# A change to a kernel

A Trainium2 kernel in raw Bass. Each change is traced through the code before it is run; then its result is given, and at the end why.

## The inputs

From the reference program:

~~~python
D_MODEL = 1024
BATCH = 1
SEQ = 512
DEPTH = 2
CHUNK = 64
Q_BLOCK = 128
EPS = 1e-6
MLA_HEADS = 6
MLA_Q_RANK = 256
MLA_KV_RANK = 128
MLA_NOPE = 64
MLA_ROPE = 32
MLA_V = 64
ROPE_THETA = 10000.0
DIFF_HEADS = 6
DIFF_QK = 32
DIFF_V = 2 * DIFF_QK
CH_HEADS = 4
CH_HD = 64
CH_LEFT = 8
CH_BAND = (CH_LEFT + 1) * CHUNK
REL_MAX = 256
N_REL = REL_MAX + CHUNK
MLA_WIDTH = MLA_HEADS * MLA_V
DIFF_WIDTH = DIFF_HEADS * DIFF_V
CH_WIDTH = CH_HEADS * CH_HD
MIX_WIDTH = MLA_WIDTH + DIFF_WIDTH + CH_WIDTH
IN_MLA = MLA_Q_RANK + MLA_KV_RANK + MLA_ROPE
IN_DIFF = 2 * DIFF_HEADS * 2 * DIFF_QK + DIFF_HEADS * DIFF_V
IN_CH = 3 * CH_WIDTH
IN_WIDTH = IN_MLA + IN_DIFF + IN_CH
D_FF = 2816
CONV_W = 3
DEPTH_2 = 1
N_HEADS_ATTN = 8
HEAD_DIM = 64
D_ATTN = N_HEADS_ATTN * HEAD_DIM
D_SSM = D_MODEL // 2
SSM_GROUP = 16
N_SSM_GROUPS = D_SSM // SSM_GROUP
SSM_STATE = 64
DT_MIN = 1e-3
DT_MAX = 1e-1
N_EXPERT_GROUPS = 4
EXPERTS_PER_GROUP = 8
TOP_K = 2
D_EXPERT = D_MODEL // 4
def setup_inputs(seed=0):
    out = dict(first_inputs(seed))
    for name, value in second_inputs(seed + 1).items():
        if name != "x":
            out[name + "_2"] = value
    return out
def setup_inputs(seed=0):
    import zlib
    import numpy as np
    out = dict(_drawn_inputs(seed))
    spreads = {}
    factors = {'mla_q_norm': 3.001,
     'mla_kv_norm': 2.957,
     'diff_norm': 3.172,
     'mla_out_norm': 2.887,
     'chunk_out_norm': 4.49,
     'norm_mix_g_2': 2.827,
     'q_norm_g_2': 7.855,
     'k_norm_g_2': 5.667,
     'ssm_A_re_2': 64.0,
     'ssm_B_im_2': 2.765,
     'ssm_C_re_2': 2.673,
     'b_router_group_2': 29.057,
     'b_router_expert_2': 8.0,
     'ssm_C_im_2': 2.835,
     'norm_ffn_g_2': 3.905}
    for name, (base, spread) in spreads.items():
        noise = np.random.default_rng([zlib.crc32(name.encode()), seed]).standard_normal(out[name].shape)
        drawn = base * np.exp(spread * noise) if base else spread * noise
        out[name] = __import__('jax').numpy.asarray(drawn.astype(out[name].dtype))
    for name, factor in factors.items():
        out[name] = (out[name] * factor).astype(out[name].dtype)
    return out
~~~

## The kernel

This version passes the check below. Parts that the changes do not touch are left out, as marked.

~~~python
import math
from contextlib import ExitStack
import concourse.bass as bass
from concourse import mybir
F32 = mybir.dt.float32
F32R = mybir.dt.float32r
I32 = mybir.dt.int32
ALU = mybir.AluOpType
ACT = mybir.ActivationFunctionType
AX_X = mybir.AxisListType.X
P = 128
T = 512
D = 1024
KD = D // P
NQ = T // P
LAYERS = 2
EPS = 1e-6
Q_RANK, KV_RANK, NOPE, ROPE, MLA_H, MLA_V = 256, 128, 64, 32, 6, 64
DIFF_H, DIFF_QK, DIFF_V = 6, 32, 64
CH_H, CH_HD, CHUNK, REL_MAX = 4, 64, 64, 256
D_FF = 2816
JF = D_FF // P
MLA_SCALE = (NOPE + ROPE) ** -0.5
DIFF_SCALE = DIFF_QK ** -0.5
CH_SCALE = CH_HD ** -0.5
# ... lines 26 to 28 left out
SLOT = 2 * KD * P
RING = 3
FEATURE_BLOCKS = 7
TOKEN_BLOCKS = 3
BLOCKS_PROJ = FEATURE_BLOCKS + TOKEN_BLOCKS
BLOCKS_MLA = 2
BLOCKS_OUT = 4
BLOCKS_FFN_IN = JF
BLOCKS_FFN_OUT = 2 * KD
BLOCK_MLA = BLOCKS_PROJ
BLOCK_OUT = BLOCK_MLA + BLOCKS_MLA
BLOCK_FFN_IN = BLOCK_OUT + BLOCKS_OUT
BLOCK_FFN_OUT = BLOCK_FFN_IN + BLOCKS_FFN_IN
LAYER_BLOCKS = BLOCK_FFN_OUT + BLOCKS_FFN_OUT
assert LAYER_BLOCKS % RING == 0
BODY = 2 * RING
SPLIT_FFN = BLOCKS_PROJ + BLOCKS_OUT
SPLIT_OUT = SPLIT_FFN + JF
SPLITS = SPLIT_OUT + BLOCKS_FFN_OUT
# ... lines 48 to 51 left out
PAR = {}
# ... lines 53 to 56 left out
    PAR[_name] = (_at, _at + _n)
    _at += _n
PAR_W = _at
CON = {}
# ... lines 61 to 81 left out
PAIR = 2 * NQ
PAIRS = HEADS // 2
assert all({PBLOCKS[t][0] for t in range(p * PAIR, p * PAIR + PAIR)} == {PBLOCKS[p * PAIR][0]} for p in range(PAIRS))
EXTRA_PROBS = 10
# ... lines 86 to 90 left out
VALUE_LAG = LAG + 2
# ... lines 92 to 101 left out
        pair, kc = divmod(t - VALUE_LAG - PAIR + 1, PAIR)
# ... lines 103 to 107 left out
def layer_outputs():
# ... lines 109 to 118 left out
    out += [(name, m) for m in range(KD) for name in ("ffn_half", "ffn_out")]
    return out
# ... lines 121 to 126 stand in the diff
    if n < FEATURE_BLOCKS:
# ... lines 128 to 150 left out
ST = SG * SN // P
# ... lines 152 to 160 left out
STEPS = NE // 2
# ... lines 162 to 189 left out
        pair, kc = divmod(t - VALUE_LAG2 - PAIR + 1, PAIR)
# ... lines 191 to 201 left out
    for pair in range(0, ST, 2):
# ... lines 203 to 217 left out
def done2(*name):
    return SECOND0 + PLACE2[name]
# ... lines 220 to 241 left out
def build(nc, a, out):
    with ExitStack() as ctx:
        def sb(name, shape, dt=F32):
            return ctx.enter_context(nc.sbuf_tensor(name, shape, dt))
        def sem(name):
            return ctx.enter_context(nc.semaphore(name))
# ... lines 248 to 256 left out
        par = sb("par", [P, PAR_W])
        con2 = sb("con2", [P, CON2_W])
        posc_i = sb("posc_i", [P, NQ], I32)
        posc = sb("posc", [P, NQ])
        lam = sb("lam", [P, 8])
        lamp = sb("lamp", [P, 2 * DIFF_QK])
        gdiff = sb("gdiff", [P, 3])
        rstd = sb("rstd", [P, 2, T])
# ... lines 265 to 269 left out
        rel = extra[:, 0:CH_H * T].rearrange("p (h t) -> p h t", h=CH_H)
        trig = extra[:, 4 * T:5 * T]
        pos_i = extra[:, 5 * T:6 * T].bitcast(I32)
        tmp = [extra[:, (2 + EXTRA_PROBS + n) * T:(3 + EXTRA_PROBS + n) * T] for n in range(4)]
# ... lines 274 to 279 left out
        work = sb("work", [P, 22 * 1024])
# ... lines 281 to 305 left out
        s5 = sb("s5", [P, 20, ST])
        s5r, s5cr, s5ci, s5nci, s5ang, s5sc, s5a, s5b, s5den, s5t = (
# ... lines 308 to 311 left out
        act_high = [act_high_first[:, n, :] for n in range(EARLY)] + [h_high[:, n, :] for n in range(KD)]
# ... lines 313 to 318 stand in the diff
        va = part(NQ * FH * FD).rearrange("p (c v) -> p c v", c=NQ)
        us = part(YT * T).rearrange("p (c t) -> p c t", c=YT)
# ... lines 321 to 359 left out
        bank = [ctx.enter_context(nc.psum_tensor(f"bank{b}", [P, T], F32)) for b in range(8)]
        def c(name, n=None):
            lo, hi = CON[name]
            return con[:, lo:hi] if n is None else con[:, lo + n:lo + n + 1]
        def c2(name, n=None):
            lo, hi = CON2[name]
            return con2[:, lo:hi] if n is None else con2[:, lo + n:lo + n + 1]
        def g(name, n):
            lo = PAR[name][0]
            return par[:, lo + n:lo + n + 1]
# ... lines 370 to 375 stand in the diff
        trig_angle = sem("trig_angle")
        trig_sin = sem("trig_sin")
        tables = sem("tables")
        squares = sem("squares")
        logs = sem("logs")
        rstd_ready = sem("rstd_ready")
        normed = sem("normed")
# ... lines 383 to 391 left out
        lam_step = sem("lam_step")
        lam_exp = sem("lam_exp")
# ... lines 394 to 407 left out
        x_added = sem("x_added")
# ... lines 409 to 421 left out
        ffn_act = sem("ffn_act")
        layer_end = sem("layer_end")
        stored = sem("stored")
        s5_step = sem("s5_step")
        s5_act = sem("s5_act")
# ... lines 427 to 495 left out
        block = ctx.enter_context(nc.Block())
# ... lines 497 to 506 stand in the diff
                else:
# ... lines 508 to 517 stand in the diff
                    load(l, FEATURE_BLOCKS + n, a["w_token"][l * TOKEN_BLOCKS + n, :, 0:w])
                load(l, BLOCK_MLA, a["w_uq"][l])
# ... lines 520 to 604 left out
        def _(pe):
            order = []
            def finish(ins, *name):
                order.append(name)
                return ins.then_inc(pe_done, 1)
# ... lines 610 to 627 stand in the diff
                    return pe.matmul(dst, low[:, at], h_high[:, k, :], start=False, stop=k == KD - 1)
                def first_two(i, n0, slot, names, b0=0):
                    pe.wait_ge(w_split, l * SPLITS + (n0 + 1))
# ... lines 631 to 779 left out
                for m in range(KD):
                    if m >= 2:
                        pe.wait_ge(x_added, l * (2 * KD) + (KD + m - 1))
                    for b, name in enumerate(("ffn_half", "ffn_out")):
                        pe.wait_ge(w_split, l * SPLITS + (SPLIT_OUT + 2 * m + b + 1))
                        low = w_low[(BLOCK_FFN_OUT + 2 * m + b) % RING]
                        for k in range(JF // 2):
# ... lines 787 to 790 left out
                            dst = bank[4 + m % 2][:]
                            pe.matmul(dst, w_high[b][:, at], act_high[kk], start=kk == 0, stop=False)
                            pe.matmul(dst, w_high[b][:, at], act_low[:, kk, :], start=False, stop=False)
                            ins = pe.matmul(dst, low[:, at], act_high[kk], start=False, stop=kk == JF - 1)
# ... lines 795 to 802 stand in the diff
            for t in range(YT):
# ... lines 804 to 810 stand in the diff
            for k in range(KD):
# ... lines 812 to 943 left out
            for m in range(KD):
# ... lines 945 to 947 left out
                for k in range(KD):
                    if m == 0:
                        pe.wait_ge(mixed, k + 1)
# ... lines 951 to 957 stand in the diff
# ... lines 958 to 1195 left out
        def _(act):
            def root(i):
# ... lines 1198 to 1231 stand in the diff
                    elif t == 3:
                        act.wait_ge(roped, l * (MLA_H + 2) + 1)
                        act.activation(stat[:, 0, 0:1], c("eps"), ACT.Copy).then_inc(feature_out, 1)
# ... lines 1235 to 1237 left out
                    else:
                        scale = 1.0 if 7 <= t < 10 or t >= 12 else (c("diff_q", t - 4) if t < 7 else CH_SCALE)
                        dst = {4: 0, 5: 1, 6: 2, 7: 3, 8: 4, 9: 5, 10: 6, 11: 7, 12: 8, 13: 9}[t]
# ... lines 1241 to 1292 left out
                for n in range(5):
                    act.wait_ge(out_logs, l * 5 + (n + 1))
                    act.activation(orst[n][:], orst[n][:], ACT.Exp, scale=-0.5).then_inc(out_rstd, 1)
                split_high(BLOCKS_PROJ + 1, 1)
# ... lines 1297 to 1309 stand in the diff
                    for s in range(2):
                        act.wait_ge(pe_done, ready + s)
                        if free is not None:
                            act.wait_ge(ffn_act, free)
                        act.activation(conv[2 * par_ + s], bank[2 * par_ + s][:], ACT.Identity,
                                       scale=conv_g(2, s, j), bias=conv_g(3, s, j)).then_inc(conv_base, 1)
# ... lines 1316 to 1318 left out
                def conv_g(tap, s, j):
                    lo = PAR["conv_w"][0] + tap * 2 * JF + s * JF
# ... lines 1321 to 1348 left out
                act_high_parts(EARLY, EARLY + KD)
# ... lines 1350 to 1368 stand in the diff
            act.wait_ge(pe_done, done2("f", 0))
            act.activation(fg[0][0:FH, :], bank[4][0:FH, :], ACT.Identity, bias=c2("b_forget")[0:FH, :]).then_inc(f_out, 1)
            for t in range(8):
                act.wait_ge(pe_done, done2("q" if t < 4 else "k", t % 4))
# ... lines 1373 to 1412 left out
            for u in range(FH * NQ):
                nk = (u % NQ + 1) * P
                act.wait_ge(maxed2, u + 1)
                act.activation(probs2[:, u % PBUF2, 0:nk], probs2[:, u % PBUF2, 0:nk], ACT.Exp, bias=stat[:, 0, u:u + 1],
                               scale=-1.0, accum_out=rsum[:, u:u + 1]).then_inc(exped2, 1)
# ... lines 1418 to 1426 left out
                   .then_inc(expert_down_in[e], 16)
# ... lines 1428 to 1436 stand in the diff
            act.wait_ge(r_step, R_EXP)
            act.activation(rt[:, 5, :, 0:EG], rt[:, 5, :, 0:EG], ACT.Exp).then_inc(r_exp, 1)
            act.activation(rs[:, 4, :], rs[:, 3, :], ACT.Exp).then_inc(r_exp, 1)
# ... lines 1440 to 1459 left out
        def _(dve):
            step = [0]
            def chain(sem_, ins, base=0):
                step[0] += 1
                ins.then_inc(sem_, 1)
                dve.wait_ge(sem_, base + step[0])
            def normalise(i, dst, gain):
                dve.wait_ge(rstd_ready, i + 1)
# ... lines 1468 to 1475 stand in the diff
            C3 = TWO_PI - C1 - C2
            MAGIC = 1.5 * 2 ** 23
            made = [0]
            def s5_do(ins):
# ... lines 1480 to 1554 stand in the diff
                    mask_and_lower(n % RING, n % 2, block_words(n), l * SPLITS + (n + 1))
# ... lines 1556 to 1561 left out
                def normalise_and_split(norm, i, gain):
                    dve.wait_ge(rstd_ready, l * 2 + (norm + 1))
                    for k in range(KD + 1):
                        if k < KD:
                            dve.scalar_tensor_tensor(h[:, k, :], x[:, k, :], gain(k), rstd[:, 1, :], ALU.mult, ALU.mult)\
                               .then_inc(normed, 1)
# ... lines 1568 to 1576 stand in the diff
                dve.tensor_tensor(lam[:, 5:6], lam[:, 4:5], g("lam_init", 0), ALU.subtract).then_inc(lam_step, 1)
                lo = PAR["diff_norm"][0]
                dve.tensor_scalar(gdiff[:], par[:, lo:lo + 3], g("one_minus_lam_init", 0), None, ALU.mult).then_inc(lam_step, 1)
                dve.wait_ge(lam_step, l * 5 + 5)
                def rope(src, dst, scale, n):
# ... lines 1582 to 1585 left out
                    dve.scalar_tensor_tensor(rope_tmp[1][64:96, :], src[96:128, :], scale, trig[96:128, :], ALU.mult, ALU.mult)\
# ... lines 1587 to 1593 stand in the diff
                dve.wait_ge(roped, l * (MLA_H + 2) + 1)
# ... lines 1595 to 1600 stand in the diff
                    dve.scalar_tensor_tensor(cqkv[:, k, :], cqkv[:, k, :], gain, tmp[2 if k < 2 else 3][:], ALU.mult, ALU.mult)\
# ... lines 1602 to 1633 left out
                def biased_minimum(u):
                    kind, hd, m, i = MAPS[u]
                    nk = (i + 1) * P
                    dve.wait_ge(pe_done, done(l, "scores", u))
                    s = bank[SCORE_BANKS[u % NSB]][:, 0:nk]
# ... lines 1639 to 1644 stand in the diff
                    near, unit = {"mla": (mask_row[:, T - nk:T], -1.0), "diff": (dist[:, at:at + nk], SLOPES[hd]),
# ... lines 1646 to 1668 left out
                def split_w_out(b):
# ... lines 1670 to 1675 stand in the diff
                    dve.wait_ge(out_rstd, l * 5 + (n + 1))
# ... lines 1677 to 1685 left out
                for m in range(KD):
                    dve.wait_ge(pe_done, done(l, "w_out", m))
# ... lines 1688 to 1699 stand in the diff
                    lo = PAR["conv_w"][0] + tap * 2 * JF + s * JF
# ... lines 1701 to 1742 left out
                dve.wait_ge(pe_done, done(l, "ffn_in", JF - 1, 1))
                split_out(1)
                split_act(EARLY, EARLY + KD)
# ... lines 1746 to 1763 stand in the diff
            dve.tensor_tensor(fg[1][0:FH, :], fg[0][0:FH, :], fg[1][0:FH, :], ALU.max).then_inc(f_step, 1)
# ... lines 1765 to 1887 left out
            for m_ in range(KD):
# ... lines 1889 to 1891 left out
                dve.tensor_tensor(gates[:, m_, :], gates[:, m_, :], bank[m_ % 2][:], ALU.mult).then_inc(mix_step, 1)
                dve.wait_ge(mix_step, m_ + 1)
                dve.tensor_tensor(gates[:, m_, :], gates[:, m_, :], gates[:, KD + m_, :], ALU.add).then_inc(mixed, 1)
# ... lines 1895 to 1901 stand in the diff
                ins.then_inc(r_step, 1)
                dve.wait_ge(r_step, made[0])
# ... lines 1904 to 2026 left out
# ... lines 2027 to 2033 stand in the diff
# ... lines 2034 to 2041 left out
    L = LAYERS
# ... lines 2043 to 2055 left out
    put("inv_freq", np.tile(inv, P // half)[:, None])
    phase = np.zeros((P, 1), f)
    phase[64:96] = math.pi / 2
    put("phase", phase)
    sign = np.ones((P, 1), f)
# ... lines 2061 to 2069 left out
    par = np.zeros((L, P, PAR_W), f)
# ... lines 2071 to 2083 left out
    rel = arr("chunk_rel_bias")[:, :, np.clip(d, -(CHUNK - 1), REL_MAX) + CHUNK - 1]
# ... lines 2085 to 2094 left out
    a["w_feature"] = np.stack([tiles(w_in[l][:, feature[256 * n:256 * n + 256]], 256) for l in range(L) for n in range(FEATURE_BLOCKS)])
# ... lines 2096 to 2106 left out
    a["w_out"] = np.stack([tiles(w[:, 256 * n:256 * n + 256], 256) for w in arr("w_out") for n in range(BLOCKS_OUT)])
# ... lines 2108 to 2114 left out
    con2 = np.zeros((P, CON2_W), f)
# ... lines 2116 to 2157 left out
    def square(w, n_out):
        k = w.shape[0] // P
        t = w.reshape(k, P, -1, P).transpose(2, 1, 0, 3)
        t = t.reshape(-1, n_out, P, k, P).transpose(0, 2, 1, 3, 4)
        return list(t.reshape(t.shape[0], P, -1))
# ... lines 2163 to 2182 left out
~~~

## The check

Each version is built for the chip and then run in the instruction-level simulator with its race detector on. The run must end, and the outputs must be finite and agree with the reference within bounds. A version can fail by a data race, a semaphore race, a deadlock, NaN or inf, wrong values, a read of memory that it has not written, or a refusal by the build. The simulator fills memory that was never written with NaN and refuses most reads of bytes that still belong to an earlier tile. The race detector takes semaphore waits and drains, with what follows from them, as order. Queue order serves between TensorE's matmuls and transposes, except in the row-tile case below; on another engine it does not order a compute instruction's write after an earlier compute instruction's read, whatever the distance. It also counts as data races, when nothing orders them, two engines on one PSUM bank and 32-partition quadrant, reads included; two matmuls from different row tiles of one tiling mode into one bank and quadrant; and two Pool instructions in which different Q7 cores both read or both write the same 16 partitions, the cores being counted from each operand's start partition. A wait on an engine's compute instruction covers its earlier compute instructions. Most reads of SBUF or PSUM bytes last written under another tensor's name are refused, padding included.

## Change 1, to the kernel above

~~~diff
--- before.py
+++ after.py
@@ -121,6 +121,14 @@
 LAYER_OUT = layer_outputs()
 PER_LAYER = len(LAYER_OUT)
 PLACE = {name: n + 1 for n, name in enumerate(LAYER_OUT)}
+SQUARES_AT = (0, KD, 2 * KD, 3 * KD, 4 * KD, 6 * KD)
+SUMS_AT = (0, 0, KD - 2, 2 * (KD - 2), 3 * (KD - 2), 5 * (KD - 2))
+FINAL, FFN2 = 2 * LAYERS, 2 * LAYERS + 1
+X_PARTS = 4
+def squares_at(i, k, part=0):
+    return SQUARES_AT[i] + ((2 * k + part) if i == FINAL else k) + 1
+def sums_at(i, k, part=0):
+    return SUMS_AT[i] + ((2 * (k - 1) + part) if i == FINAL else k - 1) + 1
 def done(l, *name):
     return l * PER_LAYER + (PER_LAYER + PLACE[name])
 def last_use(n):
@@ -313,6 +321,15 @@
         act_high += [h_low[:, n, :] for n in range(KD)] + [act_high_last[:]]
         act_part = [work[:, (JF + 6 + n) * T:(JF + 7 + n) * T] for n in range(EARLY)] + [h_part[:, n, :] for n in range(KD)]
         act_part += [h[:, n, :] for n in range(KD)] + [conv[0]]
+        sum_tiles = [work[:, (JF + 1 + n) * T:(JF + 2 + n) * T] for n in range(5)]
+        table_tmp = [work[:, (41 + n) * T:(42 + n) * T] for n in range(3)]
+        both_gains = s5[:, 17, 0:KD]
+        def square_tiles(i, part=0):
+            if i == FFN2:
+                return h[:, 0, :], (h[:, 1, :], h[:, 2, :])
+            if part:
+                return rstd[:, 0, :], (sum_tiles[3], sum_tiles[4])
+            return sum_tiles[0], (sum_tiles[1], sum_tiles[2])
         used[0] = 0
         qa = part(FH * T).rearrange("p (h t) -> p h t", h=FH)
         ka = part(FH * T).rearrange("p (h t) -> p h t", h=FH)
@@ -370,6 +387,12 @@
         pe_done = sem("pe_done")
         x_in = sem("x_in")
         con_in = sem("con_in")
+        con2_in = sem("con2_in")
+        rel_in = sem("rel_in")
+        summed = sem("summed")
+        final_log = sem("final_log")
+        final_act = sem("final_act")
+        final_step = sem("final_step")
         pos_in = sem("pos_in")
         par_in = sem("par_in")
         arrived = [sem(f"arrived{s}") for s in range(RING)]
@@ -497,10 +520,11 @@
         @block.sync
         def _(sp):
             sp.dma_start(con[:], a["con"]).then_inc(con_in, 16)
-            sp.dma_start(con2[:], a["con2"]).then_inc(con_in, 16)
             sp.dma_start(pos_i[:], a["pos"].to_broadcast([P, T])).then_inc(pos_in, 16)
             sp.dma_start(posc_i[:], a["posc"]).then_inc(pos_in, 16)
-            sp.dma_start(x[:], a["x"]).then_inc(x_in, 16)
+            for n in range(X_PARTS):
+                k = KD // X_PARTS
+                sp.dma_start(x[:, n * k:(n + 1) * k, :], a["x"][:, n * k:(n + 1) * k, :]).then_inc(x_in, 16)
             def load(l, n, src):
                 if n >= RING:
                     sp.wait_ge(pe_done, done(l, *last_use(n - RING)))
@@ -508,10 +532,15 @@
                     sp.wait_ge(pe_done, done(l, *last_use(n - RING + LAYER_BLOCKS)) - PER_LAYER)
                 sp.dma_start(ring[n % RING][:, 0:block_words(n)], src).then_inc(arrived[n % RING], 16)
             for l in range(LAYERS):
-                sp.wait_ge(layer_end, l + 1)
+                if l:
+                    sp.wait_ge(ffn_act, l * JF)
                 sp.dma_start(par[:], a["par"][l]).then_inc(par_in, 16)
-                sp.dma_start(rel[:], a["rel"][l]).then_inc(par_in, 16)
-                for n in range(FEATURE_BLOCKS):
+                for n in range(RING):
+                    load(l, n, a["w_feature"][l * FEATURE_BLOCKS + n])
+                if l == 0:
+                    sp.dma_start(con2[:], a["con2"]).then_inc(con2_in, 16)
+                sp.dma_start(rel[:], a["rel"][l]).then_inc(rel_in, 16)
+                for n in range(RING, FEATURE_BLOCKS):
                     load(l, n, a["w_feature"][l * FEATURE_BLOCKS + n])
                 for n in range(TOKEN_BLOCKS):
                     w = block_words(FEATURE_BLOCKS + n)
@@ -610,18 +639,22 @@
             def weights(l, n):
                 pe.wait_ge(arrived[n % RING], l * (LAYER_BLOCKS // RING * 16) + 16 * (n // RING + 1))
                 return ring[n % RING]
-            def norm_sum(i, dst, *name):
-                for k in range(KD):
-                    pe.wait_ge(squares, i * KD + (k + 1))
-                    ins = pe.matmul(dst[:], c("ones"), h[:, k, :], start=k == 0, stop=k == KD - 1)
-                if name:
-                    finish(ins, *name)
+            def norm_sum(i, dst, *name, part=0):
+                acc, pair = square_tiles(i, part)
+                pe.wait_ge(summed, sums_at(i, KD - 2, part))
+                pe.matmul(dst[:], c("ones"), acc, start=True, stop=False)
+                pe.wait_ge(squares, squares_at(i, KD - 1, part))
+                finish(pe.matmul(dst[:], c("ones"), pair[(KD - 1) % 2], start=False, stop=True), *name)
+            pe.sem_inc(pe_done, PER_LAYER)
+            pe.wait_ge(con_in, 16)
+            for l in range(LAYERS):
+                if l:
+                    norm_sum(l * 2, bank[7], "norm", 0)
                 else:
-                    ins.then_inc(pe_done, 1)
-            pe.sem_inc(pe_done, PER_LAYER)
-            pe.wait_ge(con_in, 32)
-            for l in range(LAYERS):
-                norm_sum(l * 2, bank[7], "norm", 0)
+                    for k in range(KD):
+                        pe.wait_ge(squares, squares_at(0, k))
+                        ins = pe.matmul(bank[7][:], c("ones"), h[:, k, :], start=k == 0, stop=k == KD - 1)
+                    finish(ins, "norm", 0)
                 def three(dst, high, low, at, k):
                     pe.matmul(dst, high[:, at], h_high[:, k, :], start=k == 0, stop=False)
                     pe.matmul(dst, high[:, at], h_low[:, k, :], start=False, stop=False)
@@ -795,8 +828,8 @@
                         finish(ins, name, m)
             assert order == LAYERS * LAYER_OUT
             del order[:]
-            norm_sum(2 * LAYERS, bank[7], "norm2", 0)
-            norm_sum(2 * LAYERS + 1, bank[7], "norm2", 1)
+            norm_sum(FINAL, bank[7], "norm2", 0)
+            norm_sum(FINAL, bank[6], "norm2", 1, part=1)
             def weights2(n):
                 pe.wait_ge(arrived[n % RING], RING0 + 16 * (n // RING + 1))
                 return ring[n % RING]
@@ -804,7 +837,7 @@
                 w = weights2(B2_U + t // 2)
                 for k in range(KD):
                     if t == 0:
-                        pe.wait_ge(normed, (2 * LAYERS + 1) * KD + k + 1)
+                        pe.wait_ge(normed, 2 * LAYERS * KD + k + 1)
                     ins = pe.matmul(bank[t][:], w[:, (k * 2 + t % 2) * P:(k * 2 + t % 2 + 1) * P], h[:, k, :],
                                     start=k == 0, stop=k == KD - 1)
                 finish(ins, "u", t)
@@ -951,7 +984,7 @@
                     ins = pe.matmul(bank[2 + m % 2][:], w[:, (k * 2 + m % 2) * P:(k * 2 + m % 2 + 1) * P], gates[:, k, :],
                                     start=k == 0, stop=k == KD - 1)
                 finish(ins, "w_out2", m)
-            norm_sum(2 * LAYERS + 2, bank[7], "norm2", 2)
+            norm_sum(FFN2, bank[7], "norm2", 2)
             for k in range(KD):
                 pe.wait_ge(normed, (2 * LAYERS + 2) * KD + k + 1)
                 for tc in range(NQ):
@@ -1198,34 +1231,43 @@
                 act.activation(rstd[:, 0, :], bank[7][:], ACT.Ln, scale=1.0 / D, bias=c("eps")).then_inc(logs, 1)
                 act.wait_ge(logs, i + 1)
                 act.activation(rstd[:, 1, :], rstd[:, 0, :], ACT.Exp, scale=-0.5).then_inc(rstd_ready, 1)
-            act.wait_ge(con_in, 32)
-            act.activation(s5[:, 15, :], c2("log_dt"), ACT.Exp).then_inc(s5_act, 1)
-            act.wait_ge(s5_step, 2)
-            act.activation(s5r, s5a[:, 0, :], ACT.Exp).then_inc(s5_act, 1)
-            act.wait_ge(s5_step, S5_ANGLE)
-            act.activation(s5sc, s5ang, ACT.Sin).then_inc(s5_act, 1)
-            act.wait_ge(trig_angle, 12)
-            act.activation(trig[:], tmp[0][:], ACT.Sin).then_inc(trig_sin, 1)
-            act.wait_ge(x_in, 16)
+            def square(i, k, part=0):
+                acc, pair = square_tiles(i, part)
+                if k >= 3:
+                    act.wait_ge(summed, sums_at(i, k - 2, part))
+                act.activation(pair[k % 2] if k else acc, x[:, k, :], ACT.Square, scale=c("final_norm", k) if part else 1.0)\
+                   .then_inc(squares, 1)
             act.preload_act_table_set("natural_log_exp_and_others")
+            act.wait_ge(con_in, 16)
+            for k in range(KD):
+                act.wait_ge(x_in, 16 * (k * X_PARTS // KD + 1))
+                act.activation(h[:, k, :], x[:, k, :], ACT.Square).then_inc(squares, 1)
             for l in range(LAYERS):
-                for k in range(KD):
-                    if k == 0:
-                        act.wait_ge(layer_end, l + 1)
-                    act.activation(h[:, k, :], x[:, k, :], ACT.Square).then_inc(squares, 1)
                 def split_high(n, par_, words=SLOT):
                     act.wait_ge(w_lowered, n + (l * SPLITS + 1))
                     act.activation(w_high[par_][:, 0:words], w_part[par_][:, 0:words], ACT.Copy).then_inc(w_split, 1)
-                split_high(0, 0)
                 act.wait_ge(pe_done, done(l, "norm", 0))
                 root(l * 2)
-                act.wait_ge(lam_step, l * 5 + 2)
-                act.activation(lam[:, 2:4], lam[:, 0:2], ACT.Exp).then_inc(lam_exp, 1)
+                if l == 0:
+                    split_high(0, 0)
                 split_high(1, 1)
                 for k in range(KD):
                     act.wait_ge(h_lowered, l * (3 * KD) + (k + 1))
                     act.activation(h_high[:, k, :], h_part[:, k, :], ACT.Copy).then_inc(h_split, 1)
+                act.wait_ge(lam_step, l * 5 + 2)
+                act.activation(lam[:, 2:4], lam[:, 0:2], ACT.Exp).then_inc(lam_exp, 1)
+                if l == 0:
+                    act.wait_ge(con2_in, 16)
+                    act.activation(s5[:, 15, :], c2("log_dt"), ACT.Exp).then_inc(s5_act, 1)
                 for t in range(14):
+                    if l == 0 and t == 3:
+                        act.wait_ge(s5_step, 2)
+                        act.activation(s5r, s5a[:, 0, :], ACT.Exp).then_inc(s5_act, 1)
+                        act.wait_ge(s5_step, S5_ANGLE)
+                        act.activation(s5sc, s5ang, ACT.Sin).then_inc(s5_act, 1)
+                        act.wait_ge(trig_angle, 12)
+                        act.activation(trig[:], table_tmp[0][:], ACT.Sin).then_inc(trig_sin, 1)
+                        act.preload_act_table_set("natural_log_exp_and_others")
                     act.wait_ge(pe_done, done(l, "feature", t))
                     if t < 3:
                         act.activation(cqkv[:, t, :], bank[t % 4][:], ACT.Copy).then_inc(feature_out, 1)
@@ -1297,13 +1339,13 @@
                 for k in range(KD):
                     act.wait_ge(h_lowered, l * (3 * KD) + (KD + k + 1))
                     act.activation(h_high[:, k, :], h_part[:, k, :], ACT.Copy).then_inc(h_split, 1)
-                for b in range(2, BLOCKS_OUT):
-                    split_high(BLOCKS_PROJ + b, b % 2)
-                act.wait_ge(pe_done, done(l, "w_out", KD - 1))
-                for k in range(KD):
-                    act.wait_ge(x_added, l * (2 * KD) + (k + 1))
-                    act.activation(h[:, k, :], x[:, k, :], ACT.Square).then_inc(squares, 1)
-                split_high(SPLIT_FFN, 0)
+                for m in range(KD):
+                    if m % 2 and m // 2 + 2 < BLOCKS_OUT:
+                        split_high(BLOCKS_PROJ + m // 2 + 2, m // 2 % 2)
+                    act.wait_ge(x_added, l * (2 * KD) + (m + 1))
+                    square(l * 2 + 1, m)
+                    if m == 5:
+                        split_high(SPLIT_FFN, 0)
                 act.wait_ge(pe_done, done(l, "norm", 1))
                 root(l * 2 + 1)
                 def conv_tap(j, par_, ready, free):
@@ -1350,19 +1392,27 @@
                 silu(1, l * (2 * JF) + 2 * JF)
                 act_high_parts(EARLY + KD, JF)
                 act.preload_act_table_set("natural_log_exp_and_others")
-                for n in range(2, BLOCKS_FFN_OUT):
-                    split_high(SPLIT_OUT + n, n % 2, words)
-            def squares_of_x():
-                for k in range(KD):
-                    act.activation(h[:, k, :], x[:, k, :], ACT.Square).then_inc(squares, 1)
-            act.wait_ge(x_added, LAYERS * 2 * KD)
-            squares_of_x()
+                for m in range(KD):
+                    if m + 1 < KD:
+                        split_high(SPLIT_OUT + 2 * m + 2, 0, words)
+                        split_high(SPLIT_OUT + 2 * m + 3, 1, words)
+                    elif l + 1 < LAYERS:
+                        split_high(SPLITS, 0)
+                    act.wait_ge(x_added, l * (2 * KD) + (KD + m + 1))
+                    if l + 1 < LAYERS:
+                        square(l * 2 + 2, m)
+                    else:
+                        square(FINAL, m)
+                        square(FINAL, m, part=1)
             act.wait_ge(pe_done, done2("norm2", 0))
-            root(2 * LAYERS)
-            act.wait_ge(normed, (2 * LAYERS + 1) * KD)
-            squares_of_x()
-            act.wait_ge(pe_done, done2("norm2", 1))
-            root(2 * LAYERS + 1)
+            act.activation(sum_tiles[0], bank[7][:], ACT.Ln, scale=1.0 / D, bias=c("eps")).then_inc(final_log, 1)
+            act.wait_ge(final_log, 1)
+            act.activation(sum_tiles[1], sum_tiles[0], ACT.Exp, scale=-1.0).then_inc(final_act, 1)
+            act.activation(rstd[:, 1, :], sum_tiles[0], ACT.Exp, scale=-0.5).then_inc(final_act, 1)
+            act.wait_ge(final_step, 1)
+            act.activation(sum_tiles[1], sum_tiles[2], ACT.Ln, scale=1.0 / D, bias=c("eps")).then_inc(final_log, 1)
+            act.wait_ge(final_log, 2)
+            act.activation(sum_tiles[3], sum_tiles[1], ACT.Exp, scale=-0.5).then_inc(final_act, 1)
             for t in range(YT):
                 act.wait_ge(pe_done, done2("u", t))
                 act.activation(us[:, t, :], bank[t][:], ACT.Copy).then_inc(u_out, 1)
@@ -1428,9 +1478,9 @@
             act.wait_ge(pe_done, done2("pattn", KD - 1))
             for k in range(KD):
                 act.wait_ge(x_added2, k + 1)
-                act.activation(h[:, k, :], x[:, k, :], ACT.Square).then_inc(squares, 1)
+                square(FFN2, k)
             act.wait_ge(pe_done, done2("norm2", 2))
-            root(2 * LAYERS + 2)
+            root(2 * LAYERS)
             for n in range(2 * NQ):
                 act.wait_ge(pe_done, done2("ht", n))
                 act.activation(ht[n // 2][:, n % 2 * T:(n % 2 + 1) * T], bank[4 + n % 4][:], ACT.Copy).then_inc(turned_out, 1)
@@ -1468,8 +1518,14 @@
                 for k in range(KD):
                     dve.scalar_tensor_tensor(dst[:, k, :], x[:, k, :], gain(k), rstd[:, 1, :], ALU.mult, ALU.mult)\
                        .then_inc(normed, 1)
+            def add_square(i, k, part=0):
+                acc, pair = square_tiles(i, part)
+                dve.wait_ge(squares, squares_at(i, k, part))
+                if k >= 2:
+                    dve.wait_ge(summed, sums_at(i, k - 1, part))
+                dve.tensor_tensor(acc, acc, pair[k % 2], ALU.add).then_inc(summed, 1)
             dve.wait_ge(pos_in, 32)
-            dve.wait_ge(con_in, 32)
+            dve.wait_ge(con_in, 16)
             TWO_PI = 2 * math.pi
             C1 = 6.28125
             C2 = 0.0019350051879882812
@@ -1480,75 +1536,71 @@
                 made[0] += 1
                 ins.then_inc(s5_step, 1)
                 dve.wait_ge(s5_step, made[0])
-            dve.wait_ge(s5_act, 1)
-            th, thc = s5ang[:, 0, :], s5ang[:, 1, :]
-            s5_do(dve.tensor_tensor(th, c2("a_im"), s5[:, 15, :], ALU.mult))
-            s5_do(dve.tensor_tensor(s5a[:, 0, :], c2("a_re"), s5[:, 15, :], ALU.mult))
-            s5_do(dve.tensor_scalar(thc, th, 1.0 / TWO_PI, MAGIC, ALU.mult, ALU.add))
-            s5_do(dve.tensor_scalar(thc, thc, MAGIC, None, ALU.subtract))
+            def s5_angles():
+                dve.wait_ge(s5_act, 1)
+                th, thc = s5ang[:, 0, :], s5ang[:, 1, :]
+                s5_do(dve.tensor_tensor(th, c2("a_im"), s5[:, 15, :], ALU.mult))
+                s5_do(dve.tensor_tensor(s5a[:, 0, :], c2("a_re"), s5[:, 15, :], ALU.mult))
+                s5_do(dve.tensor_scalar(thc, th, 1.0 / TWO_PI, MAGIC, ALU.mult, ALU.add))
+                s5_do(dve.tensor_scalar(thc, thc, MAGIC, None, ALU.subtract))
+                for cc in (C1, C2, C3):
+                    s5_do(dve.scalar_tensor_tensor(th, thc, -cc, th, ALU.mult, ALU.add))
+                s5_do(dve.tensor_scalar(thc, th, math.pi / 2, None, ALU.add))
+                s5_do(dve.tensor_scalar(s5den, thc, math.pi, -TWO_PI, ALU.is_gt, ALU.mult))
+                s5_do(dve.tensor_tensor(thc, thc, s5den, ALU.add))
+                s5_do(dve.tensor_scalar(s5ang, s5ang, 3.1415925, -3.1415925, ALU.min, ALU.max))
+                assert made[0] == S5_ANGLE
+            dve.memset(lam[:, 6:7], 0.0).then_inc(layer_end, 1)
+            chain(trig_angle, dve.tensor_copy(table_tmp[1][:], pos_i[:]))
+            chain(trig_angle, dve.tensor_scalar(table_tmp[0][:], table_tmp[1][:], c("inv_freq"), None, ALU.mult))
+            chain(trig_angle, dve.tensor_scalar(table_tmp[2][:], table_tmp[0][:], 1.0 / TWO_PI, MAGIC, ALU.mult, ALU.add))
+            chain(trig_angle, dve.tensor_scalar(table_tmp[2][:], table_tmp[2][:], MAGIC, None, ALU.subtract))
             for cc in (C1, C2, C3):
-                s5_do(dve.scalar_tensor_tensor(th, thc, -cc, th, ALU.mult, ALU.add))
-            s5_do(dve.tensor_scalar(thc, th, math.pi / 2, None, ALU.add))
-            s5_do(dve.tensor_scalar(s5den, thc, math.pi, -TWO_PI, ALU.is_gt, ALU.mult))
-            s5_do(dve.tensor_tensor(thc, thc, s5den, ALU.add))
-            s5_do(dve.tensor_scalar(s5ang, s5ang, 3.1415925, -3.1415925, ALU.min, ALU.max))
-            assert made[0] == S5_ANGLE
-            chain(trig_angle, dve.tensor_copy(tmp[1][:], pos_i[:]))
-            chain(trig_angle, dve.tensor_scalar(tmp[0][:], tmp[1][:], c("inv_freq"), None, ALU.mult))
-            chain(trig_angle, dve.tensor_scalar(tmp[2][:], tmp[0][:], 1.0 / TWO_PI, MAGIC, ALU.mult, ALU.add))
-            chain(trig_angle, dve.tensor_scalar(tmp[2][:], tmp[2][:], MAGIC, None, ALU.subtract))
-            for cc in (C1, C2, C3):
-                chain(trig_angle, dve.scalar_tensor_tensor(tmp[0][:], tmp[2][:], -cc, tmp[0][:], ALU.mult, ALU.add))
-            chain(trig_angle, dve.tensor_scalar(tmp[0][:], tmp[0][:], c("phase"), None, ALU.add))
-            chain(trig_angle, dve.tensor_scalar(tmp[2][:], tmp[0][:], math.pi, -TWO_PI, ALU.is_gt, ALU.mult))
-            chain(trig_angle, dve.tensor_tensor(tmp[0][:], tmp[0][:], tmp[2][:], ALU.add))
-            chain(trig_angle, dve.tensor_scalar(tmp[0][:], tmp[0][:], 3.1415925, -3.1415925, ALU.min, ALU.max))
+                chain(trig_angle, dve.scalar_tensor_tensor(table_tmp[0][:], table_tmp[2][:], -cc, table_tmp[0][:], ALU.mult, ALU.add))
+            chain(trig_angle, dve.tensor_scalar(table_tmp[0][:], table_tmp[0][:], c("phase"), None, ALU.add))
+            chain(trig_angle, dve.tensor_scalar(table_tmp[2][:], table_tmp[0][:], math.pi, -TWO_PI, ALU.is_gt, ALU.mult))
+            chain(trig_angle, dve.tensor_tensor(table_tmp[0][:], table_tmp[0][:], table_tmp[2][:], ALU.add))
+            chain(trig_angle, dve.tensor_scalar(table_tmp[0][:], table_tmp[0][:], 3.1415925, -3.1415925, ALU.min, ALU.max))
             chain(trig_angle, dve.tensor_copy(posc[:], posc_i[:]))
-            dve.wait_ge(trig_sin, 1)
-            chain(tables, dve.tensor_scalar(trig[:], trig[:], c("sign"), None, ALU.mult), -12)
-            dve.memset(lam[:, 6:7], 0.0).then_inc(layer_end, 1)
-            at = 0
-            for i in range(NQ):
+            def signed_sines():
+                dve.wait_ge(trig_sin, 1)
+                chain(tables, dve.tensor_scalar(trig[:], trig[:], c("sign"), None, ALU.mult), -12)
+            def distances(i):
                 nk = (i + 1) * P
+                at = P * i * (i + 1) // 2
                 seg = dist[:, at:at + nk]
-                chain(tables, dve.tensor_scalar(seg, tmp[1][:, 0:nk], posc[:, i:i + 1], None, ALU.subtract), -12)
-                chain(tables, dve.tensor_scalar(tmp[2][:, 0:nk], seg, -1.0, None, ALU.mult), -12)
-                chain(tables, dve.tensor_tensor(seg, seg, tmp[2][:, 0:nk], ALU.max), -12)
+                chain(tables, dve.tensor_scalar(seg, table_tmp[1][:, 0:nk], posc[:, i:i + 1], None, ALU.subtract), -12)
+                chain(tables, dve.tensor_scalar(table_tmp[2][:, 0:nk], seg, -1.0, None, ALU.mult), -12)
+                chain(tables, dve.tensor_tensor(seg, seg, table_tmp[2][:, 0:nk], ALU.max), -12)
                 chain(tables, dve.memset(dist[0:CHUNK, at + nk - CHUNK:at + nk], -MASKED), -12)
-                at += nk
-            dve.wait_ge(s5_act, 3)
-            s5_do(dve.tensor_tensor(s5a[:, 0, :], s5r, s5sc[:, 1, :], ALU.mult))
-            s5_do(dve.tensor_scalar(s5a[:, 0, :], s5a[:, 0, :], -1.0, None, ALU.add))
-            s5_do(dve.tensor_tensor(s5a[:, 1, :], s5r, s5sc[:, 0, :], ALU.mult))
-            s5_do(dve.tensor_tensor(s5b[:, 0, :], c2("a_re"), c2("a_re"), ALU.mult))
-            s5_do(dve.tensor_tensor(s5b[:, 1, :], c2("a_im"), c2("a_im"), ALU.mult))
-            s5_do(dve.tensor_tensor(s5den, s5b[:, 0, :], s5b[:, 1, :], ALU.add))
-            s5_do(dve.reciprocal(s5den, s5den))
-            s5_do(dve.tensor_tensor(s5b[:, 0, :], s5a[:, 0, :], c2("a_re"), ALU.mult))
-            s5_do(dve.tensor_tensor(s5b[:, 1, :], s5a[:, 1, :], c2("a_im"), ALU.mult))
-            s5_do(dve.tensor_tensor(s5cr, s5b[:, 0, :], s5b[:, 1, :], ALU.add))
-            s5_do(dve.tensor_tensor(s5cr, s5cr, s5den, ALU.mult))
-            s5_do(dve.tensor_tensor(s5b[:, 0, :], s5a[:, 1, :], c2("a_re"), ALU.mult))
-            s5_do(dve.tensor_tensor(s5b[:, 1, :], s5a[:, 0, :], c2("a_im"), ALU.mult))
-            s5_do(dve.tensor_tensor(s5ci, s5b[:, 0, :], s5b[:, 1, :], ALU.subtract))
-            s5_do(dve.tensor_tensor(s5ci, s5ci, s5den, ALU.mult))
-            s5_do(dve.tensor_scalar(s5nci, s5ci, -1.0, None, ALU.mult))
-            assert made[0] == S5_STEPS
+            def s5_factors():
+                dve.wait_ge(s5_act, 3)
+                s5_do(dve.tensor_tensor(s5a[:, 0, :], s5r, s5sc[:, 1, :], ALU.mult))
+                s5_do(dve.tensor_scalar(s5a[:, 0, :], s5a[:, 0, :], -1.0, None, ALU.add))
+                s5_do(dve.tensor_tensor(s5a[:, 1, :], s5r, s5sc[:, 0, :], ALU.mult))
+                s5_do(dve.tensor_tensor(s5b[:, 0, :], c2("a_re"), c2("a_re"), ALU.mult))
+                s5_do(dve.tensor_tensor(s5b[:, 1, :], c2("a_im"), c2("a_im"), ALU.mult))
+                s5_do(dve.tensor_tensor(s5den, s5b[:, 0, :], s5b[:, 1, :], ALU.add))
+                s5_do(dve.reciprocal(s5den, s5den))
+                s5_do(dve.tensor_tensor(s5b[:, 0, :], s5a[:, 0, :], c2("a_re"), ALU.mult))
+                s5_do(dve.tensor_tensor(s5b[:, 1, :], s5a[:, 1, :], c2("a_im"), ALU.mult))
+                s5_do(dve.tensor_tensor(s5cr, s5b[:, 0, :], s5b[:, 1, :], ALU.add))
+                s5_do(dve.tensor_tensor(s5cr, s5cr, s5den, ALU.mult))
+                s5_do(dve.tensor_tensor(s5b[:, 0, :], s5a[:, 1, :], c2("a_re"), ALU.mult))
+                s5_do(dve.tensor_tensor(s5b[:, 1, :], s5a[:, 0, :], c2("a_im"), ALU.mult))
+                s5_do(dve.tensor_tensor(s5ci, s5b[:, 0, :], s5b[:, 1, :], ALU.subtract))
+                s5_do(dve.tensor_tensor(s5ci, s5ci, s5den, ALU.mult))
+                s5_do(dve.tensor_scalar(s5nci, s5ci, -1.0, None, ALU.mult))
+                s5_do(dve.tensor_tensor(both_gains, c("final_norm"), c2("mix_norm"), ALU.mult))
+                assert made[0] == S5_STEPS
             for l in range(LAYERS):
-                dve.wait_ge(par_in, l * 32 + 32)
-                lo = PAR["lam"][0]
-                lam4 = par[:, lo:lo + 4 * DIFF_QK].rearrange("p (a b d) -> p a b d", a=2, b=2)
-                dve.tensor_tensor(lamp[:].rearrange("p (a d) -> p a d", a=2), lam4[:, :, 0, :], lam4[:, :, 1, :], ALU.mult)\
-                   .then_inc(lam_step, 1)
-                dve.wait_ge(lam_step, l * 5 + 1)
-                dve.reduce_sum(lam[:, 0:2], lamp[:].rearrange("p (a d) -> p a d", a=2), AX_X).then_inc(lam_step, 1)
                 def mask_and_lower(slot, par_, words, count):
                     dve.tensor_scalar(w_part[par_][:, 0:words].bitcast(I32), ring[slot][:, 0:words].bitcast(I32), HIGH_BITS,
                                       None, ALU.bitwise_and).then_inc(w_masked, 1)
                     dve.wait_ge(w_masked, count)
                     dve.tensor_tensor(w_low[slot][:, 0:words], ring[slot][:, 0:words], w_part[par_][:, 0:words],
                                       ALU.subtract).then_inc(w_lowered, 1)
-                def split_proj(n):
+                def split_proj(n, l=l):
                     if n >= 2:
                         dve.wait_ge(pe_done, done(l, *last_use(n - 2)))
                     dve.wait_ge(arrived[n % RING], l * (LAYER_BLOCKS // RING * 16) + 16 * (n // RING + 1))
@@ -1568,9 +1620,18 @@
                         if k:
                             dve.wait_ge(normed, l * (2 * KD) + (norm * KD + k))
                             split_tile(i, k - 1)
-                split_proj(0)
+                if l == 0:
+                    split_proj(0)
                 split_proj(1)
+                dve.wait_ge(par_in, l * 16 + 16)
                 normalise_and_split(0, 0, lambda k: g("attn_norm", k))
+                lo = PAR["lam"][0]
+                lam4 = par[:, lo:lo + 4 * DIFF_QK].rearrange("p (a b d) -> p a b d", a=2, b=2)
+                dve.tensor_tensor(lamp[:].rearrange("p (a d) -> p a d", a=2), lam4[:, :, 0, :], lam4[:, :, 1, :], ALU.mult)\
+                   .then_inc(lam_step, 1)
+                dve.wait_ge(lam_step, l * 5 + 1)
+                dve.reduce_sum(lam[:, 0:2], lamp[:].rearrange("p (a d) -> p a d", a=2), AX_X).then_inc(lam_step, 1)
+                split_proj(2)
                 dve.wait_ge(lam_exp, l + 1)
                 dve.tensor_tensor(lam[:, 4:5], lam[:, 3:4], lam[:, 2:3], ALU.subtract).then_inc(lam_step, 1)
                 dve.wait_ge(lam_step, l * 5 + 3)
@@ -1587,7 +1648,9 @@
                        .then_inc(rope_step, 1)
                     dve.wait_ge(rope_step, l * (2 * (MLA_H + 1)) + 2 * (n + 1))
                     return dve.tensor_tensor(dst, rope_tmp[0][64:96, :], rope_tmp[1][64:96, :], ALU.add)
-                split_proj(2)
+                if l == 0:
+                    s5_angles()
+                    signed_sines()
                 dve.wait_ge(pe_done, done(l, "feature", 3))
                 rope(bank[3], km[64:96, 0, :], 1.0, 0).then_inc(roped, 1)
                 split_proj(3)
@@ -1595,6 +1658,11 @@
                 dve.tensor_copy(km[64:96, 1:MLA_H, :], km[64:96, 0:1, :].to_broadcast([32, MLA_H - 1, T])).then_inc(roped, 1)
                 for n in range(4, FEATURE_BLOCKS + 2):
                     split_proj(n)
+                    if l == 0 and n == 4:
+                        s5_factors()
+                    elif l == 0 and n < FEATURE_BLOCKS:
+                        distances(2 * n - 10)
+                        distances(2 * n - 9)
                 for k in range(3):
                     dve.wait_ge(mla_rstd, l * 2 + (1 if k < 2 else 2))
                     gain = g("q_norm", k) if k < 2 else g("kv_norm", 0)
@@ -1639,6 +1707,7 @@
                     dst = probs[u % PBUF][:, 0:nk]
                     if u == 0:
                         dve.wait_ge(mask_made, 2 * l + 2)
+                        dve.wait_ge(rel_in, l * 16 + 16)
                     if u >= PBUF:
                         dve.wait_ge(pe_done, done(l, "turn", PBLOCK_OF[u - PBUF]))
                     at = P * i * (i + 1) // 2
@@ -1670,6 +1739,11 @@
                     n = BLOCK_OUT + b
                     dve.wait_ge(arrived[n % RING], l * (LAYER_BLOCKS // RING * 16) + 16 * (n // RING + 1))
                     mask_and_lower(n % RING, b % 2, SLOT, l * SPLITS + (BLOCKS_PROJ + b + 1))
+                def split(j, jj):
+                    n = BLOCK_FFN_IN + jj
+                    dve.wait_ge(arrived[n % RING], l * (LAYER_BLOCKS // RING * 16)
+                                + (0 if isinstance(j, int) else r * (BODY // RING * 16)) + 16 * (n // RING + 1))
+                    mask_and_lower(n % RING, jj % 2, SLOT, j + (l * SPLITS + (SPLIT_FFN + 1)))
                 split_w_out(0)
                 split_w_out(1)
                 for n, (lo, hi) in enumerate(OUT_NORM_TILES):
@@ -1688,12 +1762,10 @@
                     if m % 2 and m // 2 + 2 < BLOCKS_OUT:
                         split_w_out(m // 2 + 2)
                     dve.tensor_tensor(x[:, m, :], x[:, m, :], bank[5 + m % 2][:], ALU.add).then_inc(x_added, 1)
-                def split(j, jj):
-                    n = BLOCK_FFN_IN + jj
-                    dve.wait_ge(arrived[n % RING], l * (LAYER_BLOCKS // RING * 16)
-                                + (0 if isinstance(j, int) else r * (BODY // RING * 16)) + 16 * (n // RING + 1))
-                    mask_and_lower(n % RING, jj % 2, SLOT, j + (l * SPLITS + (SPLIT_FFN + 1)))
-                split(0, 0)
+                    if m >= 2:
+                        add_square(l * 2 + 1, m - 1)
+                    if m == 5:
+                        split(0, 0)
                 split(1, 1)
                 normalise_and_split(1, 2, lambda k: g("ffn_norm", k))
                 def conv_g(tap, s, j):
@@ -1746,18 +1818,35 @@
                 conv_rest(JF - 1, JF - 1)
                 split_act(EARLY + KD, JF)
                 for m in range(KD):
+                    dve.wait_ge(pe_done, done(l, "ffn_half", m))
                     if m + 1 < KD:
-                        dve.wait_ge(pe_done, done(l, "ffn_half", m))
                         split_out(2 * m + 2)
+                    elif l + 1 < LAYERS:
+                        split_proj(0, l + 1)
                     dve.wait_ge(pe_done, done(l, "ffn_out", m))
                     if m + 1 < KD:
                         split_out(2 * m + 3)
-                    ins = dve.tensor_tensor(x[:, m, :], x[:, m, :], bank[4 + m % 2][:], ALU.add).then_inc(x_added, 1)
+                    dve.tensor_tensor(x[:, m, :], x[:, m, :], bank[4 + m % 2][:], ALU.add).then_inc(x_added, 1)
+                    if m >= 2:
+                        if l + 1 < LAYERS:
+                            add_square(l * 2 + 2, m - 1)
+                        else:
+                            add_square(FINAL, m - 1)
+                            add_square(FINAL, m - 1, part=1)
                 dve.wait_ge(x_added, l * (2 * KD) + 2 * KD)
                 dve.memset(lam[:, 7:8], 0.0).then_inc(layer_end, 1)
-            normalise(2 * LAYERS, x, lambda k: c("final_norm", k))
-            dve.wait_ge(normed, (2 * LAYERS + 1) * KD)
-            normalise(2 * LAYERS + 1, h, lambda k: c2("mix_norm", k))
+            dve.wait_ge(final_act, 2)
+            dve.wait_ge(pe_done, done2("norm2", 1))
+            dve.tensor_tensor(sum_tiles[2], bank[6][:], sum_tiles[1], ALU.mult).then_inc(final_step, 1)
+            dve.wait_ge(final_act, 3)
+            dve.tensor_tensor(rstd[:, 0, :], rstd[:, 1, :], sum_tiles[3], ALU.mult).then_inc(final_step, 1)
+            dve.wait_ge(final_step, 2)
+            for k in range(KD):
+                dve.scalar_tensor_tensor(h[:, k, :], x[:, k, :], both_gains[:, k:k + 1], rstd[:, 0, :], ALU.mult, ALU.mult)\
+                   .then_inc(normed, 1)
+            for k in range(KD):
+                dve.scalar_tensor_tensor(x[:, k, :], x[:, k, :], c("final_norm", k), rstd[:, 1, :], ALU.mult, ALU.mult)\
+                   .then_inc(normed, 1)
             dve.wait_ge(f_out, 1)
             dve.tensor_scalar(fg[1][0:FH, :], fg[0][0:FH, :], -1.0, None, ALU.mult).then_inc(f_step, 1)
             dve.wait_ge(f_step, 1)
@@ -1895,7 +1984,9 @@
             for m_ in range(KD):
                 dve.wait_ge(pe_done, done2("w_out2", m_))
                 dve.tensor_tensor(x[:, m_, :], x[:, m_, :], bank[2 + m_ % 2][:], ALU.add).then_inc(x_added2, 1)
-            normalise(2 * LAYERS + 2, h, lambda k: c2("ffn_norm", k))
+                if m_ >= 2:
+                    add_square(FFN2, m_ - 1)
+            normalise(2 * LAYERS, h, lambda k: c2("ffn_norm", k))
             made[0] = 1
             def r_do(ins):
                 made[0] += 1
@@ -2027,7 +2118,7 @@
 HEAD_EVAC2 = VALUE_LAG2 + PAIR + NQ
 YSTEPS = 4
 S5_ANGLE = 11
-S5_STEPS = 27
+S5_STEPS = 28
 R_EXP = 1 + 4 + 1 + 4 + 1 + 1 + 1 + 4 + 1 + 1 + 4 + 2
 def layout(inputs):
     import numpy as np
~~~

### Trace

**1. Inventory, in diff order.**
- Counters: `SQUARES_AT`, `SUMS_AT`, `squares_at`, `sums_at`, `FINAL`=4, `FFN2`=5, `X_PARTS`=4.
- Views: `sum_tiles` are tiles 23 to 27 of `work`, `table_tmp` tiles 41 to 43, `both_gains` is `s5` row 17.
- Semaphores `con2_in`, `rel_in`, `summed`, `final_log`, `final_act`, `final_step`.
- SP: `con2` moves later, `x` becomes four DMAs on `x_in`, layer 1 starts on `ffn_act`, `rel` goes after three weight loads.
- PE: `norm_sum` becomes two matmuls. The final norm has two sums, in banks 7 and 6.
- ACT: squares are taken per tile, S5 and trig work moves into layer 0's feature loop, and the final norms are rewritten.
- DVE: functions for the tables, `add_square`, moved splits, final norm algebra.
- `S5_STEPS` 27 to 28.

**2. Counts of squares and sums.** Per norm, `add_square` runs for m=2..7, so k=1..6, six adds. Norm 0 has none. `SUMS_AT` = 0, 0, 6, 12, 18, 30, with FINAL adding 12. Squares: 8 each for 0..3, then 16 for FINAL, giving bases 0, 8, 16, 24, 32, 48. Both agree with the loops.

**3. Pair tiles.** k=1 writes pair[1], k=2 pair[0], and k=3 pair[1] after `act.wait_ge(summed, sums_at(i, 1, part))`. At k=7 ACT waits for sum 5. DVE adds k=5 in its m=6 trip, before m=7, so nothing is circular. The last square goes straight from pair[1] to PE, behind both `summed` and `squares`.

**4. Can the new feature order deadlock?** ACT before the loop needs `lam_step` 2. DVE gives it after normalising, before `split_proj(2)`. That split needs feature 1, which rests on split 0. DVE then waits `s5_act` 1, given before ACT's t loop. `signed_sines` needs ACT at t=3, which needs features 0 to 2 and the 11 S5 steps just made. ACT's split of block 2 is in left-out lines, but its lowering precedes all of this on DVE. The angle steps count 4+3+4=11 and the factors 16+1=17, total 28. The trig chain is 1+1+1+1+3+1+1+1+1+1=12. Distances: n=5 gives rows 0 and 1, n=6 rows 2 and 3. No cycle shows.

**5. Layer 1's early loads.** `par` waits for `ffn_act` 22. Its increments are left out. `load(1, 2)` waits for the last use of layer 0's final block, so the `rel` DMA behind it starts only after layer 0's last ffn_out. `dve.wait_ge(rel_in, l * 16 + 16)` guards the first score map. Each layer makes one `par_in` and one `rel_in` increment of 16, matching the waits.

**6. `split_proj(0, l + 1)`.** It runs after `ffn_half` 7. Slot 0 was last read by ffn_out 6, `w_part[0]` and `w_high[0]` by the half just finished. The count is (l+1)*SPLITS+1, equal to ACT's `split_high(SPLITS, 0)`. In the w_out loop, `split(0, 0)` at m=5 uses slot 16%3=1, whose w_out block 1 is finished. ACT overwrites `w_high[0]` only after `x_added` 6, so w_out 5 has finished reading it.

**7. Final norm.** Bank 7 holds the sum of x², bank 6 the sum of (g·x)². `sum_tiles[1]` is exp(-ln(ms+eps)), r squared. Its product with bank 6, scaled by 1/D plus eps, is the second mean square. DVE then forms rstd0 = r·r2, and `h` takes both gains while `x` takes one. ACT overwrites `sum_tiles[1]` only after `final_step` 1. `sum_tiles[3]` is free since norm2 1 is done. PE's `normed` wait 2·LAYERS·KD+k+1 meets the `h` writes, which come first. The next base, (2·LAYERS+2)·KD, and `root(2 * LAYERS)` agree. `both_gains` has 8 of ST=16 columns and is written in `s5_factors`. Whether row 17 is free is in left-out lines.

**8. Aliasing.** What else lives in `work` tiles 23 to 27 and 41 to 43 is left out, as are Pool's waits on `layer_end`, whose first increment is now earlier. Nothing printed shows a clash.

**9. The split load of x.** SP issues
`sp.dma_start(x[:, n * k:(n + 1) * k, :], ...).then_inc(x_in, 16)`
for n=0..3, with no wait between them. The consumer does
`act.wait_ge(x_in, 16 * (k * X_PARTS // KD + 1))`.
By hand: k=0,1 wait 16; k=2,3 wait 32; k=4,5 wait 48; k=6,7 wait 64. All four DMAs can be in flight together. Does 16 mean part 0 has landed? The Trainium skill on DMA states that up to 16 engines each post +1 independently, and that completion is not FIFO per issuing engine. It also states that with two DMAs in flight on one semaphore, a wait for the earlier one can be met by the later one's early increments, with stale reads measured.

**10. Is some other line closing that?** Each part has 128 partitions, so it spreads over 16 engines. Engine 0 may post for parts 0 and 1 while engine 15 has posted for neither. The count can then reach 16 with part 0 incomplete. ACT has no other wait on x before `act.activation(h[:, k, :], x[:, k, :], ACT.Square)`: `con_in` covers only `con`. SP does not wait between the issues, and sharing its queue does not order completions. Only k=6,7, waiting for the full 64, are sound.

**11. Comparison with the other shared semaphores.** `pos_in` carries two DMAs but is awaited at its total, 32. `par_in` and `rel_in` have one DMA per layer, far apart. In `load`, `arrived[slot]` has its next load held by `pe_done`. `con_in` and `con2_in` have one DMA each. Only `x_in` is awaited at a partial value with several increments outstanding.

**12. Weighing.** The `x_in` waits at 16, 32 and 48 can be met by different DMAs' increments. These are nearly the first waits ACT performs, and the ambiguity exists on every schedule. The underlying read of x could also be called a data race, but the direct fault is the wait itself. The count arithmetic, deadlock and value checks found nothing earlier. The forecast is a semaphore race on `x_in`. What could overturn it is a detector that takes one queue's DMAs as finishing in order.

Verdict before the run: it fails with a semaphore race (chance of passing: 23 in 100).

### Result

The version failed with a semaphore race.

~~~text
SemaphoreRace: Activation (I-9772) waits for semaphore $101 x_in >= 16, which can be met by SP (I-55) (incremented it to 16) and also by SP (I-58) (incremented it to 64): on hardware the wait may pass after either.
~~~

## Trying a fix

Steps 9 to 12 found the reported fault: the Activation wait `x_in` >= 16 can be met by SP I-55 or by SP I-58, because four DMAs share one count and are awaited at 16, 32 and 48. Each part needs its own semaphore. The closing normalisation also lacks an order, so one DVE wait is added.

~~~diff
--- before.py
+++ after.py
@@ -386,5 +386,5 @@
             return par[:, lo + n:lo + n + 1]
         pe_done = sem("pe_done")
-        x_in = sem("x_in")
+        x_in = [sem(f"x_in{n}") for n in range(X_PARTS)]
         con_in = sem("con_in")
         con2_in = sem("con2_in")
@@ -525,5 +525,5 @@
             for n in range(X_PARTS):
                 k = KD // X_PARTS
-                sp.dma_start(x[:, n * k:(n + 1) * k, :], a["x"][:, n * k:(n + 1) * k, :]).then_inc(x_in, 16)
+                sp.dma_start(x[:, n * k:(n + 1) * k, :], a["x"][:, n * k:(n + 1) * k, :]).then_inc(x_in[n], 16)
             def load(l, n, src):
                 if n >= RING:
@@ -1241,5 +1241,5 @@
             act.wait_ge(con_in, 16)
             for k in range(KD):
-                act.wait_ge(x_in, 16 * (k * X_PARTS // KD + 1))
+                act.wait_ge(x_in[k * X_PARTS // KD], 16)
                 act.activation(h[:, k, :], x[:, k, :], ACT.Square).then_inc(squares, 1)
             for l in range(LAYERS):
@@ -1845,4 +1845,5 @@
                 dve.scalar_tensor_tensor(h[:, k, :], x[:, k, :], both_gains[:, k:k + 1], rstd[:, 0, :], ALU.mult, ALU.mult)\
                    .then_inc(normed, 1)
+            dve.wait_ge(normed, (2 * LAYERS + 1) * KD)
             for k in range(KD):
                 dve.scalar_tensor_tensor(x[:, k, :], x[:, k, :], c("final_norm", k), rstd[:, 1, :], ALU.mult, ALU.mult)\
~~~

Each `x_in[n]` gets one increment of 16, so its wait at 16 names one DMA, and every tile of x is read after its own part. The added `normed` wait at 40 follows 32 layer increments and the eight for `h`, so it can be met, and it orders the in-place writes of x after the reads. Risks are three more semaphores, a left-out use of `x_in`, and aliasing in left-out lines of `work`. None looks likely enough to outweigh the repair. Chance of passing: 70 in 100.

The patched version passed the check.

The run confirms the `x_in` repair, which cures the reported fault and keeps the four-part load; the patched version was not run on a chip. The wait on `normed` adds an order that was lacking, which no message reported. In change 1 the first of the two loops reads `x[:, k, :]` and the second overwrites it, with no wait between them on DVE, and by the rule of the check queue order on that engine does not order a write after an earlier read.

## Why change 1 failed

The rule that decides is one from the Trainium skill on DMA: engines post their +1 independently, so of two DMAs in flight on one semaphore the later one's early increments can fill the earlier one's count. Before the change one DMA fed `x_in`, and the wait was for its full 16. A chip could be harmed too: the skill reports stale reads on trn2 from such sharing. That was not run for this kernel.

The trace in hindsight. The forecast was right; steps 9 and 10 decided it. Step 6 is loose in one phrase: `w_part[0]` is read by ACT's `split_high`, not by the half itself, but PE waits on `w_split` before the half, so that read has finished too. Step 7's "ST=16" is an inference, since `SG` and `SN` are left out of the printed kernel; the input constants give 32 * 64 / 128 = 16. Step 7 checked who waits for the `h` writes but missed that nothing orders the in-place writes of `x` after the reads of `x` in the `h` loop. The result settles the doubt in step 12 about queue order. Steps 4, 5, 7 and 8 rested partly on left-out lines; the patched version keeps those parts, with one wait added between the two loops of the final norm, and passes.

To carry over. When one DMA is split into several on one semaphore, check that each wait is for the full total of all that can be in flight; a wait for a partial total needs a semaphore per part, or every increment that it does not count ordered after that wait or after the increments that it counts.
